# A change to a kernel

A Trainium2 kernel in raw Bass. Each change is traced through the code before it is run; then its result is given, and at the end why.

## The inputs

From the reference program:

~~~python
D_MODEL = 1024
BATCH = 1
SEQ = 256
DEPTH = 1
ATTN_HEADS = 8
ATTN_KV_GROUPS = 2
HEAD_DIM = 64
IDX_HEADS = 4
IDX_DIM = 64
TOPK_MAX = 256
Q_BLOCK = 128
NUM_BUCKETS = 32
MAX_DISTANCE = 128
HGRN_HEADS = 4
HGRN_DIM = 128
HGRN_CHUNK = 64
CONV_W = 512
CONV_K = 3
D_FF = 4 * D_MODEL
ATTN_W = ATTN_HEADS * HEAD_DIM
KV_W = ATTN_KV_GROUPS * HEAD_DIM
HGRN_W = HGRN_HEADS * HGRN_DIM
N_BRANCH = 3
EPS = 1e-6
SPLITS = (ATTN_W, KV_W, KV_W,
          IDX_HEADS * IDX_DIM, IDX_DIM, IDX_HEADS,
          HGRN_W, HGRN_W, HGRN_W, HGRN_W,
          CONV_W, CONV_W, CONV_W,
          N_BRANCH * D_MODEL)
D_IN_PROJ = sum(SPLITS)
DEPTH_2 = 2
CHUNK = 64
QBLOCK = 128
H_FOX = 8
H_CHK = 8
N_LEFT_CHUNKS = 8
BAND = (N_LEFT_CHUNKS + 1) * CHUNK
REL_CLIP = 256
N_REL = CHUNK - 1 + REL_CLIP + 1
FORGET_BIAS = 3.0
H_SB = 8
H_MLA = 8
Q_LORA = 384
KV_LORA = 256
NOPE_DIM = 64
ROPE_DIM = 32
V_DIM = 64
ROPE_THETA = 10000.0
D_FF_2 = 4 * D_MODEL
N_EVEN = (DEPTH_2 + 1) // 2
def setup_inputs(seed=0):
    out = dict(first_inputs(seed))
    for name, value in second_inputs(seed + 1).items():
        if name != "x":
            out[name + "_2"] = value
    return out
def setup_inputs(seed=0):
    import zlib
    import numpy as np
    out = dict(_drawn_inputs(seed))
    spreads = {}
    factors = {'q_norm_g': 8.0,
     'k_norm_g': 8.0,
     'hgrn_norm_g': 8.0,
     'ln_mlp_g': 3.003,
     'norm_mix_2': 2.672,
     'rel_bias_2': 4.986,
     'q_norm_2': 8.0,
     'kv_norm_2': 7.033}
    for name, (base, spread) in spreads.items():
        noise = np.random.default_rng([zlib.crc32(name.encode()), seed]).standard_normal(out[name].shape)
        drawn = base * np.exp(spread * noise) if base else spread * noise
        out[name] = __import__('jax').numpy.asarray(drawn.astype(out[name].dtype))
    for name, factor in factors.items():
        out[name] = (out[name] * factor).astype(out[name].dtype)
    return out
~~~

## The kernel

This version passes the check below. Parts that the changes do not touch are left out, as marked.

~~~python
from contextlib import ExitStack
import concourse.bass as bass
import numpy as np
from concourse import mybir
F32 = mybir.dt.float32
F32R = mybir.dt.float32r
I32 = mybir.dt.int32
ALU = mybir.AluOpType
ACT = mybir.ActivationFunctionType
AX = mybir.AxisListType
P = 128
S = 256
TT = S // P
# ... lines 14 to 16 left out
RAW = 4
# ... lines 18 to 28 left out
def plan():
# ... lines 30 to 42 left out
    for name, kind, cols in (("aq", "T", 512), ("akv", "T", 260), ("iqk", "F", 384), ("hf", "F", 512),
                             ("hq", "F", 512), ("hi", "T", 512), ("cc", "F", 512), ("ch", "F", 512),
                             ("cb", "F", 512), ("hg", "T", 512)):
        add(name, kind, cols, KT)
    for b in (2, 1, 0):
        add(f"g{b}0", "T", 512, KT)
        add(f"g{b}1", "T", 512, KT)
        add(f"u{b}0", "T", 512, 4)
        add(f"u{b}1", "T", 512, 4)
# ... lines 52 to 58 stand in the diff
    u += 8
    pair += 2
    mlp(1)
    for name, kind, cols, nkt in (("sq", "F", 512, KT), ("sk", "F", 512, KT), ("sv", "T", 512, KT),
                                  ("cq", "T", 384, KT), ("ckv", "T", 288, KT), ("uq0", "T", 512, 3),
                                  ("uq1", "T", 256, 3), ("kn", "T", 512, 2), ("vn", "T", 512, 2)):
        add(name, kind, cols, nkt)
    jobs["wob"] = dict(kind="O", u0=u, n=8, pair=pair % 2)
# ... lines 67 to 70 left out
JOBS, UNITS = plan()
C_ID, C_FLIP, C_TRI, C_ONE, C_NSUF, C_NONE, C_Z, C_CM, C_Z2, C_CK, C_ST, C_BD = (P * i for i in range(12))
C_OH = 12 * P
C_FREQ = C_OH + 384
C_BLK = C_FREQ + 16
# ... lines 76 to 82 stand in the diff
    _e = int(np.floor(np.log2(_rest))) - 7
    _part = float(np.floor(_rest / 2.0**_e) * 2.0**_e)
    TURN.append(_part)
    _rest -= _part
# ... lines 87 to 93 stand in the diff
        sems = {}
        def sem(name):
            if name not in sems:
                sems[name] = ctx.enter_context(nc.semaphore(name))
            return sems[name]
        raw = sb("raw", [P, RAW, UNIT])
# ... lines 100 to 105 left out
        cst = sb("cst", [P, N_CONST])
        sml = sb("sml", [P, N_SMALL])
        bm = sb("bm", [P, 8, 3 * P])
        stat = sb("stat", [P, 256])
        posi = sb("posi", [P, TT], I32)
        arena = sb("arena", [P, ARENA])
        ps = ctx.enter_context(nc.psum_tensor("ps", [P, 8, 512], F32))
        W0, W1, W2, W3 = 4, 5, 6, 7
        at = [0]
        def area(n, start=None):
            if start is not None:
                at[0] = start
            v = arena[:, at[0]:at[0] + n]
            at[0] += n
            assert at[0] <= ARENA, at[0]
            return v
        def c3(ap, **k):
            return ap.rearrange("p (a b) -> p a b", **k)
        def cs(col, n=P):
            return cst[:, col:col + n]
# ... lines 126 to 154 left out
        mixed = arena[:, 9 * 1024 + 512:9 * 1024 + 512 + 2048].rearrange("p (a b) -> p a b", a=TT)
# ... lines 156 to 162 left out
        imask = hF[:, 384:768]
        Hank = gate.rearrange("p a b -> p (a b)").rearrange("p (a b) -> p a b", a=8)
# ... lines 165 to 167 left out
        gbc = arena[:, 5120:6144]
        a2 = 4096
        fq = c3(area(1024, a2), a=4)
        fk = c3(area(1024), a=4)
        fv = c3(area(1024), a=TT)
        bq = c3(area(1024), a=4)
# ... lines 174 to 181 stand in the diff
        ckt = c3(area(576), a=TT)
        sq = c3(area(1024), a=4)
        sk = c3(area(1024), a=4)
# ... lines 185 to 195 left out
        rsB = kTd
# ... lines 197 to 202 left out
        st20 = stat[:, 8:28]
        rs20 = stat[:, 28:48]
        nt20 = stat[:, 48:68]
# ... lines 206 to 212 left out
        cnq = stat[:, 150:166]
        hdT = stat[:, 200:232]
        bias1 = stat[:, 255:256]
# ... lines 216 to 254 left out
        def _(sp):
            for t in range(TT):
                sp.dma_start(x[:, t, :], x_in[t * P:(t + 1) * P, :]).then_inc(sem(f"x_in{t}"), 16)
            sp.dma_start(cst[:, 0:P], const[:, 0:P]).then_inc(sem("id_in"), 16)
            sp.dma_start(sml[:], small).then_inc(sem("id_in"), 16)
# ... lines 260 to 270 stand in the diff
            for u in range(RAW):
                load(u, u)
            sp.dma_start(cst[:, P:N_CONST], const[:, P:N_CONST]).then_inc(sem("c_in"), 16)
            sp.dma_start(stat[0:32, 232:240], relb).then_inc(sem("relb_in"), 16)
            sp.dma_start(posi[:], pos).then_inc(sem("p_in"), 16)
            mid_mlp0 = JOBS["mlp0"]["u0"] // RAW * RAW + 60
# ... lines 277 to 283 stand in the diff
                for half in range(2):
                    sp.wait_ge(sem("y_out"), 2 * t + half + 1)
                    c = slice(half * 512, (half + 1) * 512)
                    sp.dma_start(out[t * P:(t + 1) * P, c], x[:, t, c]).then_inc(sem("stored"), 16)
            sp.wait_ge(sem("stored"), 16 * 2 * TT)
        @block.tensor
        def _(pe):
# ... lines 291 to 314 left out
            def unit(name, k, X, after=None, mid=None):
# ... lines 316 to 319 left out
                pe.wait_ge(sem("lo_done"), u + 1)
# ... lines 321 to 349 left out
            def tr(o, i, n=P):
                return pe.transpose(o, i, cst[0:n, C_ID:C_ID + n])
# ... lines 352 to 360 left out
            def turn_mixed(half):
                pe.wait_ge(sem("mixed"), 5 + half)
# ... lines 363 to 378 left out
            def att_logits(a, n, q, k):
                t = n // 4
                N = 8 * a + n
                if a == 2 and n in (0, 2):
                    pe.wait_ge(sem("evac_v"), 4 + n // 2)
# ... lines 384 to 468 left out
            seq = []
# ... lines 470 to 474 left out
            for u, (name, k, X) in enumerate(seq):
# ... lines 476 to 495 left out
                if u == 11:
                    pe.wait_ge(sem("evac"), evac_no["iqk"] + 1)
                    pe.wait_ge(sem("qk_T"), 1)
                    for t in range(TT):
                        w = P * (t + 1)
                        for h in range(4):
                            g = slice(64 * (h % 2), 64 * (h % 2) + 64)
# ... lines 503 to 517 stand in the diff
                        pe.wait_ge(sem("att_on"), 2)
                    hgrn((u - 38) // 3, (u - 38) % 3)
                if u == 51:
# ... lines 521 to 535 left out
            def mlp(i):
                base = JOBS[f"mlp{i}"]["u0"]
                def up(g, u, r=0):
                    if g < 2:
                        b = pair_free((f"mlp{i}", g))
                    else:
                        pe.wait_ge(sem("evac"), r * 2 + (evac_no[f"mlp{i}"] + g - 1))
                        b = 2 * ((pair_of[f"mlp{i}"] + g) % 2)
                    for k in range(4):
                        pe.wait_ge(sem("lo_done"), r * 16 + (u + k + 1))
# ... lines 546 to 551 left out
                def down(g, u, r=0):
                    pe.wait_ge(sem("m_lo"), r * 2 + (NG * i + g + 1))
                    for k in range(4):
                        pe.wait_ge(sem("lo_done"), r * 16 + (u + k + 1))
# ... lines 556 to 577 left out
            def out_unit(name, k, mid=None):
# ... lines 579 to 583 left out
                pe.wait_ge(sem("lo_done"), u + 1)
# ... lines 585 to 606 left out
            def mh_q(T):
                return lambda h, t: T[64 * (h % 2):64 * (h % 2) + 64, h // 2, t * P:(t + 1) * P]
            def mh_k(T):
                return lambda h, w: T[64 * (h % 2):64 * (h % 2) + 64, h // 2, 0:w]
            def mh_v(T):
                return lambda h, kt: T[:, kt, 64 * h:64 * h + 64]
            operands = {1: (mh_q(fq), mh_k(fk), mh_v(fv)), 2: (mh_q(bq), mh_k(bk), mh_v(bv)),
                        3: (lambda h, t: qTm[0:96, h, t * P:(t + 1) * P], lambda h, w: kTm[0:96, h, 0:w], mh_v(vnt))}
# ... lines 615 to 621 stand in the diff
                    if (a, n) == (3, -1):
                        pe.wait_ge(sem("ml_T"), 4)
# ... lines 624 to 654 stand in the diff
            for k in range(4):
                out_unit("woa", k, lambda: steps(steps_ab, len(seq) + k, 0))
                steps(steps_ab, len(seq) + k, 1)
# ... lines 658 to 669 left out
            def sb_scores(h):
# ... lines 671 to 675 left out
                pe.matmul(ps[:, b, S:S + P], sk[g, h // 2, P:S], sq[g, h // 2, P:S], start=False, stop=True,
                          skip_group_check=True)
# ... lines 678 to 680 left out
            def sb_sums(h):
# ... lines 682 to 686 left out
                pe.matmul(ps[:, b, S:S + P], cs(C_NSUF), n[:, S:S + P], start=False, stop=True,
                          skip_group_check=True).then_inc(sem("sb_r"), 1)
            def sb_values(h):
# ... lines 690 to 696 left out
                m = pe.matmul(ps[g, b, P:S], sv[:, 1, 64 * h:64 * h + 64], a[:, S:S + P], start=False, stop=True,
                              skip_group_check=True)
# ... lines 699 to 708 left out
            seq = [(n, k) for n in ("sq", "sk", "sv", "cq", "ckv", "uq0", "uq1", "kn", "vn")
                   for k in range(JOBS[n]["n"])]
            for u, (name, k) in enumerate(seq):
# ... lines 712 to 721 left out
                if u == 10:
                    pe.wait_ge(sem("evac_v"), evac_v_no["sk"])
                    sb_scores(0)
                if 11 <= u < 19:
                    h = u - 11
                    sb_sums(h)
                    if h == 1:
                        pe.wait_ge(sem("evac"), evac_no["sv"] + 1)
# ... lines 730 to 745 left out
            pe.wait_ge(sem("evac"), evac_no["kn"] + 1)
# ... lines 747 to 758 left out
        def _(act):
            link_no = [0]
            def link(i):
                link_no[0] += 1
                i.then_inc(sem("act_link"), 1)
                act.wait_ge(sem("act_link"), link_no[0])
            def hi(u, r=0):
                if u >= UNITS:
                    return
                act.wait_ge(sem(f"ld{u % RAW}"), r * (16 * 16 // RAW) + 16 * (u // RAW + 1))
                if u >= RING:
                    act.wait_ge(sem("used"), r * 16 + (u - RING + 1))
                act.activation(whi[:, u % RING, :], raw[:, u % RAW, :], ACT.Copy).then_inc(sem("hi_done"), 1)
            def evac(name, dst, func=ACT.Copy, scale=1.0, wait=None, rows=None):
                j = JOBS[name]
                b = 2 * pair_of[name]
                act.wait_ge(sem("used"), last_unit(name) + 1)
                for s, v in wait or ():
                    act.wait_ge(sem(s), v)
                if j["kind"] == "F":
                    n = j["cols"] // P
                    src = ps[:, b:b + 2, :].rearrange("p a (b c) -> p (a b) c", b=2)[:, 0:n, :]
                else:
                    src = ps[:, b:b + 2, 0:j["cols"]]
                if name == "kn":
                    src = src.rearrange("p t (h n) -> p t h n", h=8)
                if rows is not None:
                    act.wait_ge(sem("n_rs"), rows)
                    act.activation(dst[:, 0, :], src[:, 0, :], func, scale=rs[:, 0:1])
                    act.activation(dst[:, 1, :], src[:, 1, :], func, scale=rs[:, 1:2]).then_inc(sem("evac"), 1)
                    return
                act.activation(dst, src, func, scale=scale).then_inc(sem("evac"), 1)
# ... lines 791 to 808 left out
            def rsqrt(r, v, ready, count, signal):
                act.wait_ge(sem(ready), count)
                link(act.activation(r, v, ACT.Ln))
                act.activation(r, r, ACT.Exp, scale=-0.5).then_inc(sem(signal), 1)
            def att_step(a, n):
                def exps(n):
# ... lines 815 to 819 left out
                    for j, h in enumerate(PAIR_HEADS[n % 4]):
                        c = 8 * (n // 4) + h
                        m = act.activation(Pb[:, n % 2, j * w:(j + 1) * w], Lb[:, n % 2, j * w:(j + 1) * w], ACT.Exp,
                                           bias=nmx[:, c:c + 1], accum_out=sums[:, c:c + 1])
# ... lines 824 to 841 left out
            for t in range(TT):
                act.wait_ge(sem(f"x_in{t}"), 16)
# ... lines 844 to 854 left out
                "hf": (hz, ACT.Copy, 1.0, ()), "hq": (hqf, ACT.Copy, 1.0, ()),
                "hi": (hin, ACT.Copy, 1.0, ()), "cc": (ccT, ACT.Copy, 1.0, ()), "ch": (chT, ACT.Copy, 1.0, ()),
                "cb": (cbT, ACT.Copy, 1.0, ()), "hg": (hgt, ACT.Copy, 1.0, ()),
# ... lines 858 to 864 stand in the diff
                    L1[f"u{b}{half}"] = (up_e, ACT.Copy, 1.0, w)
            ends = {last_unit(n): n for n in L1}
            def hi_mixed(b):
                act.wait_ge(sem("mx_tr"), b + 1)
                at = mixed_at(2 * b)
                act.activation(Y8[0][:, at:at + 2, :], ps[:, W0 + b, :], ACT.Copy).then_inc(sem("mx_hi"), 1)
            for u in range(JOBS["wo0"]["u0"]):
# ... lines 872 to 877 left out
                if u in ends:
                    evac(ends[u], *L1[ends[u]])
                    if ends[u][0] == "g":
                        g = L1[ends[u]][0]
                        act.wait_ge(sem("evac"), evac_no[ends[u]] + 1)
                        link(act.activation(g, g, ACT.Ln, bias=bias1))
                        act.activation(g, g, ACT.Exp, scale=-1.0).then_inc(sem("g_ok"), 1)
                if u == 3:
                    act.wait_ge(sem("t5_ps"), 1)
                    act.activation(t5_row, ps[0:8, W0, 0:384], ACT.Copy).then_inc(sem("t5_row"), 1)
                    act.wait_ge(sem("t5_row"), 1)
                    act.dma_start(scratch[:, 0:384], t5_row).then_inc(sem("t5_out"), 16)
                if u == 6:
                    act.wait_ge(sem("t5_out"), 16)
                    act.dma_start(Hank, bass.AP(scratch.tensor, 0, [[1, P], [400, 8], [1, S]])).then_inc(sem("hank"), 16)
# ... lines 893 to 899 left out
                if u == 11:
                    for t in range(TT):
                        act.wait_ge(sem("idx"), t + 1)
                        b, w = (W2, P) if t == 0 else (W0, S)
                        act.activation((ir0 if t == 0 else ir1).rearrange("p (a b) c -> p a (b c)", a=2),
                                       ps[:, b:b + 2, 0:2 * w], ACT.Relu).then_inc(sem("idx_r"), 1)
                if u == 27:
                    act.wait_ge(sem("hg_e1"), 1)
                    link(act.activation(hE, hE, ACT.Exp))
                    act.activation(hE, hE, ACT.Ln, bias=bias1).then_inc(sem("hg_ln"), 1)
# ... lines 910 to 916 left out
                if u == 35:
                    act.activation(hE, hE, ACT.Exp, scale=-1.0)
                    act.activation(hX, hX, ACT.Exp, scale=-1.0).then_inc(sem("hg_e2"), 1)
# ... lines 920 to 931 left out
                if u == 51:
                    link(act.activation(hE, hgt.rearrange("p a b -> p (a b)"), ACT.Exp, scale=-1.0))
                    link(act.activation(hE, hE, ACT.Ln, bias=bias1))
                    act.activation(hE, hE, ACT.Exp, scale=-1.0).then_inc(sem("hg_sg"), 1)
# ... lines 936 to 951 left out
            def mlp(i):
                base = JOBS[f"mlp{i}"]["u0"]
                def up(g, u, r=0):
# ... lines 955 to 959 left out
                    act.activation(v, ps[:, b:b + 2, :].rearrange("p a b -> p (a b)"), ACT.Relu).then_inc(sem("evac"), 1)
                    act.wait_ge(sem("evac"), r * 2 + (evac_no[f"mlp{i}"] + g + 1))
# ... lines 962 to 985 left out
                    rsqrt(rs, nt, "n_v", i + 2, "n_r")
                else:
                    squares(6, 0)
# ... lines 989 to 995 stand in the diff
                for a, n in plan.get((u, part), ()):
                    att_step(a, n)
            for u in range(29):
                if u == 22:
                    y_hi(2, 0)
# ... lines 1001 to 1004 left out
                if u >= 22:
                    steps(steps_ab, u, 1)
# ... lines 1007 to 1017 stand in the diff
            norm(3, 0)
            norm(3, 1, base + 32 + LEAD)
            mlp(1)
            base = JOBS["sq"]["u0"]
            L3 = {"cq": cqt, "ckv": ckt, "sv": sv, "uq0": qtk[:, :, 0:512], "uq1": qtk[:, :, 512:768],
                  "kn": kfl.rearrange("p t (h n) -> p t h n", h=8)[:, :, :, 0:64], "vn": vnt}
            ends = {last_unit(n): n for n in L3}
            n3 = JOBS["wob"]["u0"] - base
            def sb_first(h):
# ... lines 1027 to 1029 left out
                act.activation(t, t, ACT.Ln, bias=bias1).then_inc(sem("sb_l"), 1)
            def sb_second(h):
                act.wait_ge(sem("sb_r"), h + 1)
                act.activation(sbt[:, h % 2, :], ps[:, W0 + h % 2, 0:384], ACT.Exp).then_inc(sem("sb_a"), 1)
# ... lines 1034 to 1036 left out
            def la_squares(c):
                src = (cqt, ckt[:, :, 0:256])[c]
                act.wait_ge(sem("evac"), evac_no[("cq", "ckv")[c]] + 1)
# ... lines 1040 to 1095 left out
        def _(pool):
# ... lines 1097 to 1101 left out
            pool.wait_ge(sem("evac"), evac_no["hi"] + 1)
# ... lines 1103 to 1111 left out
        def _(dve):
            link_no = [0]
            def link(i):
                link_no[0] += 1
                i.then_inc(sem("dve_link"), 1)
                dve.wait_ge(sem("dve_link"), link_no[0])
            def lo(u, r=0):
# ... lines 1119 to 1121 left out
                dve.tensor_tensor(wlo[:, u % RING, :], raw[:, u % RAW, :], whi[:, u % RING, :].bitcast(F32),
                                  ALU.subtract).then_inc(sem("lo_done"), 1)
# ... lines 1124 to 1152 left out
            def evac_v(name, dst, scale):
                dve.wait_ge(sem("used"), last_unit(name) + 1)
                b = 2 * pair_of[name]
                dve.scalar_tensor_tensor(dst, ps[:, b:b + 2, :].rearrange("p a (b c) -> p (a b) c", b=2), scale,
                                         rsB.unsqueeze(1).to_broadcast([P, 4, S]), ALU.mult,
                                         ALU.mult).then_inc(sem("evac_v"), 1)
            def evac_bank(name, dst, i):
                dve.wait_ge(sem("used"), JOBS[name]["u0"] + 2 * i + 2)
                dve.tensor_tensor(dst[:, 2 * i:2 * i + 2, :],
                                  ps[:, 2 * pair_of[name] + i, :].rearrange("p (b c) -> p b c", b=2),
                                  rsB.unsqueeze(1).to_broadcast([P, 2, S]), ALU.mult).then_inc(sem("evac_v"), 1)
# ... lines 1164 to 1226 left out
            def flat(v):
                return v.rearrange("p a b -> p (a b)")
            def mix(no):
# ... lines 1230 to 1234 left out
                dve.wait_ge(sem("evac"), evac_no[name] + 1)
                if no < 2:
                    dve.tensor_tensor(m, up_e, g, ALU.mult).then_inc(sem("mixed"), 1)
                else:
                    link(dve.tensor_tensor(up_t, up_e, g, ALU.mult))
                    dve.tensor_tensor(m, m, up_t, ALU.add).then_inc(sem("mixed"), 1)
            def lo_mixed(b):
                dve.wait_ge(sem("mx_hi"), b + 1)
# ... lines 1243 to 1248 stand in the diff
                    att_close(0, 1, y_tok)
                if u in steps_a:
                    att_step(0, steps_a[u], lambda h, t: bm[:, h, 0:P] if t == 0 else bm[:, h, P:3 * P])
# ... lines 1252 to 1260 left out
                if u == 7:
                    dve.wait_ge(sem("evac"), evac_no["akv"] + 1)
# ... lines 1263 to 1268 left out
                    dve.tensor_scalar(nt20, st20, 1.0 / 64, EPS, ALU.mult, ALU.add).then_inc(sem("qk_v"), 1)
# ... lines 1270 to 1278 left out
                if u == 12:
                    for t in range(TT):
                        dve.wait_ge(sem("idx_r"), t + 1)
# ... lines 1282 to 1290 left out
                    topk(1, u - 13)
                if u == 21:
                    link(dve.tensor_scalar(imask, isc, -2e38, NEG, ALU.is_gt, ALU.mult))
# ... lines 1294 to 1307 stand in the diff
                        dve.wait_ge(sem("evac"), evac_no["cb"] + 1)
                    conv_tap(u - 38)
                if u == 26:
                    dve.wait_ge(sem("evac"), evac_no["hq"] + 1)
                    dve.tensor_scalar(hE, flat(hz), -1.0, 30.0, ALU.mult, ALU.min).then_inc(sem("hg_e1"), 1)
                if u == 28:
                    dve.wait_ge(sem("hg_ln"), 1)
                    link(dve.scalar_tensor_tensor(hW, flat(hz), -1.0, hE, ALU.mult, ALU.max))
# ... lines 1316 to 1327 left out
                if u == 32:
                    end = c32[:, :, HB - 1:HB].to_broadcast([P, 32, HB])
                    dve.tensor_tensor(c3(hX, a=32), end, c32, ALU.subtract).then_inc(sem("hg_c"), 1)
# ... lines 1331 to 1334 left out
                if u == 37:
                    dve.tensor_tensor(hW, hW, flat(hz), ALU.mult)
                    dve.tensor_tensor(hX, hX, flat(hz), ALU.mult).then_inc(sem("hg_f"), 1)
# ... lines 1338 to 1361 left out
                if u == 43:
                    dve.wait_ge(sem("cv_hi"), 1)
                    dve.tensor_tensor(Y[1][:, 0, :, :], cv_y, Y[0][:, 0, :, :].bitcast(F32),
                                      ALU.subtract).then_inc(sem("y_lo"), 2)
                if u == 50:
# ... lines 1367 to 1369 left out
                    dve.tensor_scalar(nt20[:, 0:8], st20[:, 0:8], 1.0 / P, EPS, ALU.mult, ALU.add).then_inc(sem("hg_v"), 1)
# ... lines 1371 to 1384 left out
                if u == 53:
                    dve.tensor_tensor(hF, flat(o_all), hE, ALU.mult).then_inc(sem("hg_y"), 1)
# ... lines 1387 to 1394 left out
            def residual(r, half, bank, last, rows=False):
                for t in range(TT):
                    if t == 0:
                        dve.wait_ge(sem("acc"), 2 * r + half + 1)
                    else:
                        dve.wait_ge(sem("used"), last + 1)
# ... lines 1401 to 1421 left out
            def mlp(i):
                base = JOBS[f"mlp{i}"]["u0"]
                def up(g, r=0):
                    v = relu[:, g % 2, :]
                    dve.wait_ge(sem("evac"), r * 2 + (evac_no[f"mlp{i}"] + g + 1))
# ... lines 1427 to 1431 left out
                    dve.tensor_tensor(Y[1][:, g % 2, :, :], c3(sqr, a=4), Y[0][:, g % 2, :, :].bitcast(F32),
                                      ALU.subtract).then_inc(sem("m_lo"), 1)
# ... lines 1434 to 1448 left out
                for k in range(NG * 8 - 4, NG * 8 - 1):
                    lo(base + k + LEAD)
                    if k == NG * 8 - 3:
                        residual(2 * i + 1, 0, W0, base + k, True)
# ... lines 1453 to 1456 left out
                if i < 2:
                    lo_x(2 * i + 2, 2)
                    lo_x(2 * i + 2, 3)
                    lo(base + NG * 8 - 1 + LEAD)
                stats(2 * i + 2)
            mlp(0)
            base = JOBS["fq"]["u0"]
            causal = (cs(C_CM), cst[:, C_Z:C_Z + S])
            chunked = (cs(C_CK), cst[:, C_Z2:C_Z2 + S])
            bias_of = {1: lambda h, t: bm[:, h, 0:P] if t == 0 else bm[:, h, P:3 * P],
                       2: lambda h, t: bm2[:, h, 0:P] if t == 0 else bm2[:, h, P:3 * P],
                       3: lambda h, t: chunked[t]}
            def steps(plan, u, part):
# ... lines 1470 to 1473 left out
            for u in range(29):
# ... lines 1475 to 1481 left out
                if u != 23:
                    lo(base + u + LEAD - (u > 23))
                if u >= 22:
# ... lines 1485 to 1522 stand in the diff
            def close_out(name, r):
                p0, u0 = 2 * pair_of[name], JOBS[name]["u0"]
                for k in range(4, 7):
                    lo(u0 + k + LEAD)
                    if k == 5:
                        residual(r, 0, p0, u0 + 5)
# ... lines 1529 to 1540 left out
            def sb_first(h):
# ... lines 1542 to 1544 left out
                dve.tensor_scalar(sbt[:, h % 2, :], ps[:, W0 + h % 2, 0:384], 30.0, None, ALU.min).then_inc(sem("sb_m"), 1)
# ... lines 1546 to 1549 left out
            def sb_split(p):
                dve.wait_ge(sem("sb_hi"), p + 1)
                dve.tensor_tensor(Y[1][:, 0, p, :], ps[:, W2 + p % 2, 0:S], Y[0][:, 0, p, :].bitcast(F32),
                                  ALU.subtract).then_inc(sem("sb_lo"), 1)
# ... lines 1554 to 1563 left out
            for u in range(n3):
# ... lines 1565 to 1607 left out
                if u == 21:
                    dve.wait_ge(sem("ro_s"), 1)
                    dve.wait_ge(sem("evac"), evac_no["uq1"] + 1)
# ... lines 1611 to 1650 left out
def constants():
    i = np.arange(P)
    c = np.zeros((P, N_CONST), np.float32)
    def put(col, v):
        c[:, col:col + v.shape[1]] = v
    put(C_ID, np.eye(P))
    put(C_FLIP, np.eye(P)[::-1])
    put(C_TRI, i[:, None] <= i[None, :])
    put(C_ONE, np.ones((P, P)))
    put(C_NSUF, np.where(i[:, None] >= i[None, :], -1.0, 0.0))
    put(C_NONE, -np.ones((P, P)))
    put(C_CM, np.where(i[None, :] <= i[:, None], 0.0, NEG))
# ... lines 1663 to 1669 stand in the diff
    c[:32, C_OH:C_OH + 384] = np.arange(32)[:, None] == bucket[None, :]
    put(C_FREQ, np.broadcast_to(np.float32(10000.0) ** (-np.arange(16, dtype=np.float32) / np.float32(16)), (P, 16)))
    put(C_BLK, i[:, None] // HB == np.arange(4)[None, :])
    return c
def units_of(w, kind, kpu):
    k, cols = w.shape
    w = w.reshape(k // P, P, cols)
    if kind == "F":
# ... lines 1678 to 1684 left out
def layout(a):
# ... lines 1686 to 1688 left out
    ukv = a["w_ukv_2"][0].reshape(256, 8, 128)
    mats = {
        "aq": np.ascontiguousarray(w[:, 0:512].reshape(D, 2, 4, 64).transpose(0, 2, 1, 3)).reshape(D, 512),
        "akv": np.concatenate([w[:, 512:768], w[:, 1088:1092]], 1),
# ... lines 1693 to 1699 stand in the diff
        "kn": ukv[:, :, 0:64].reshape(256, 512), "vn": ukv[:, :, 64:128].reshape(256, 512),
        "wo0": a["w_out"][0][:, 0:512], "wo1": a["w_out"][0][:, 512:1024],
    }
# ... lines 1703 to 1726 left out
    stream = np.concatenate(parts)
    s = np.zeros((P, N_SMALL), np.float32)
    def column(col, v):
        v = v.reshape(-1, P).transpose()
        s[:, col:col + v.shape[1]] = v
# ... lines 1732 to 1735 left out
    column(G_Q, np.concatenate([a["q_norm_g"][0]] * 2))
    column(G_K, np.concatenate([a["k_norm_g"][0]] * 2))
    s[:, G_CONV:G_CONV + 12] = a["conv_w"][0].reshape(3, 4, P).transpose(2, 1, 0).reshape(P, 12)
# ... lines 1739 to 1747 stand in the diff
            "x_in": np.ascontiguousarray(a["x"][0])}
def kernel(**inputs):
    import concourse.bacc as bacc
    from concourse.bass_utils import run_bass_kernel_spmd
    nc = bacc.Bacc("TRN2", target_bir_lowering=False, num_devices=1, dynamic_dma_scratch_size=1024)
# ... lines 1753 to 1758 stand in the diff
    return r.results[0]["out"].reshape(1, S, D)
~~~

## The check

Each version is built for the chip and then run in the instruction-level simulator with its race detector on. The run must end, and the outputs must be finite and agree with the reference within bounds. A version can fail by a data race, a semaphore race, a deadlock, NaN or inf, wrong values, a read of memory that it has not written, or a refusal by the build. The simulator fills memory that was never written with NaN and refuses most reads of bytes that still belong to an earlier tile. The race detector takes semaphore waits and drains, with what follows from them, as order. Queue order serves between TensorE's matmuls and transposes, except in the row-tile case below; on another engine it does not order a compute instruction's write after an earlier compute instruction's read, whatever the distance. It also counts as data races, when nothing orders them, two engines on one PSUM bank and 32-partition quadrant, reads included; two matmuls from different row tiles of one tiling mode into one bank and quadrant; and two Pool instructions in which different Q7 cores both read or both write the same 16 partitions, the cores being counted from each operand's start partition. A wait on an engine's compute instruction covers its earlier compute instructions. Most reads of SBUF or PSUM bytes last written under another tensor's name are refused, padding included.

## Change 1, to the kernel above

~~~diff
--- before.py
+++ after.py
@@ -52,7 +52,7 @@
     add("wo0", "T", 512, KT)
     add("wo1", "T", 512, KT)
     mlp(0)
-    for name, kind, cols in (("fq", "F", 512), ("fa", "T", 8), ("fk", "F", 512), ("fv", "T", 512),
+    for name, kind, cols in (("fa", "F", 128), ("fq", "F", 512), ("fk", "F", 512), ("fv", "T", 512),
                              ("bv", "T", 512), ("bq", "F", 512), ("bk", "F", 512)):
         add(name, kind, cols, KT)
     jobs["woa"] = dict(kind="O", u0=u, n=8, pair=pair % 2)
@@ -76,7 +76,7 @@
 N_CONST = C_BLK + 4
 G_MIX, G_MLP, G_N2, G_M2 = 0, 8, 16, 32
 G_Q, G_K, G_CONV, G_CQ, G_CKV, G_H, G_BF = 48, 49, 50, 62, 65, 67, 195
-N_SMALL = 203
+N_SMALL = 196
 TURN = []
 _rest = 2 * np.pi
 for _ in range(4):
@@ -87,7 +87,7 @@
 TURN.append(float(_rest))
 MAGIC = 1.5 * 2.0**23
 ARENA = 20744
-def model(nc, stream, const, small, pos, relb, rb2, gfin, x_in, scratch, out):
+def model(nc, stream, const, small, pos, relb, rb2, gfin, x_in, scratch, decay, out):
     with ExitStack() as ctx:
         def sb(name, shape, dt=F32):
             return ctx.enter_context(nc.sbuf_tensor(name, shape, dt))
@@ -174,8 +174,11 @@
         bk = c3(area(1024), a=4)
         bv = c3(area(1024), a=TT)
         y2 = c3(area(1024), a=TT)
-        fa = c3(area(16), a=TT)
         assert at[0] < after_kvw
+        fa = arena[:, 3072:3328]
+        fz = arena[0:8, 3328:3584]
+        fe = arena[0:8, 3584:3840]
+        fsum = arena[0:8, 3840:4096]
         bm2 = arena[:, 0:3072].rearrange("p (a b) -> p a b", a=8)
         Hank2 = arena[:, 11288:11288 + 2048].rearrange("p (a b) -> p a b", a=8)
         cqt = c3(area(768, a2), a=TT)
@@ -260,11 +263,16 @@
             def load(slot, u):
                 sp.dma_start(raw[:, slot, :], stream[u, :, :]).then_inc(sem(f"ld{slot}"), 16)
             def loads(first, last):
+                for u in range(first, min(last, -(-first // RAW) * RAW)):
+                    sp.wait_ge(sem("lo_done"), u - RAW + 1)
+                    load(u % RAW, u)
+                first = min(last, -(-first // RAW) * RAW)
                 whole = (last - first) // RAW
-                with sp.Fori(0, whole) as r:
-                    for slot in range(RAW):
-                        sp.wait_ge(sem("lo_done"), r * RAW + (first + slot - RAW + 1))
-                        load(slot, r * RAW + (first + slot))
+                if whole:
+                    with sp.Fori(0, whole) as r:
+                        for slot in range(RAW):
+                            sp.wait_ge(sem("lo_done"), r * RAW + (first + slot - RAW + 1))
+                            load(slot, r * RAW + (first + slot))
                 for u in range(first + whole * RAW, last):
                     sp.wait_ge(sem("lo_done"), u - RAW + 1)
                     load(u % RAW, u)
@@ -277,7 +285,14 @@
             mid_mlp2 = JOBS["mlp2"]["u0"] // RAW * RAW + 32
             loads(RAW, mid_mlp0)
             sp.dma_start(Hank2, bass.AP(rb2.tensor, 0, [[1, P], [400, 8], [1, S]])).then_inc(sem("hank"), 16)
-            loads(mid_mlp0, mid_mlp2)
+            fox = JOBS["fa"]["u0"] // RAW * RAW
+            loads(mid_mlp0, fox + 16)
+            sp.wait_ge(sem("fx_sum"), 1)
+            sp.dma_start(decay, fsum).then_inc(sem("fx_out"), 16)
+            loads(fox + 16, fox + 18)
+            sp.wait_ge(sem("fx_out"), 16)
+            sp.dma_start(bm[:, :, P:3 * P], bass.AP(decay.tensor, 0, [[0, P], [S, 8], [1, S]])).then_inc(sem("fx_all"), 16)
+            loads(fox + 18, mid_mlp2)
             sp.dma_start(gbc, bass.AP(gfin.tensor, 0, [[0, P], [1, D]])).then_inc(sem("g_in"), 16)
             loads(mid_mlp2, UNITS)
             for t in range(TT):
@@ -503,15 +518,9 @@
                             o = ps[:, (W2 if t == 0 else W0) + h % 2, (h // 2) * w:(h // 2 + 1) * w]
                             m = pe.matmul(o, iqk[g, h // 2, t * P:(t + 1) * P], iqk[g, 2, 0:w], start=True, stop=True)
                         m.then_inc(sem("idx"), 1)
-                if u == 22:
-                    pe.wait_ge(sem("hank"), 16)
-                    pe.wait_ge(sem("idx_r"), 2)
-                    for g in range(4):
-                        pe.matmul(ps[:, W0 + g, :], cs(C_FLIP), Hank[:, 2 * g:2 * g + 2, :],
-                                  start=True, stop=True).then_inc(sem("bm_ps"), 1)
                 if u in steps_a:
                     if u == 23:
-                        pe.wait_ge(sem("bm_ok"), 1)
+                        pe.wait_ge(sem("idx_r"), 2)
                     att_step(0, steps_a[u], dsa_q, dsa_k, dsa_v)
                 if 38 <= u < 50:
                     if u == 38:
@@ -615,7 +624,7 @@
             def steps(plan, u, part):
                 for a, n in plan.get((u, part), ()):
                     if (a, n) == (1, -1):
-                        pe.wait_ge(sem("bm_ok"), 2)
+                        pe.wait_ge(sem("fx_q"), 1)
                         pe.wait_ge(sem("evac_v"), evac_v_no["fk"])
                     if (a, n) == (2, -1):
                         pe.wait_ge(sem("y_lo"), 8)
@@ -624,31 +633,17 @@
                     if n == 1:
                         pe.wait_ge(sem("evac"), evac_no[{1: "fv", 2: "bv", 3: "vn"}[a]] + 1)
                     att_step(a, n, *operands[a])
-            seq = [(n, k) for n in ("fq", "fa", "fk", "fv", "bv", "bq", "bk") for k in range(JOBS[n]["n"])]
+            seq = [(n, k) for n in ("fa", "fq", "fk", "fv", "bv", "bq", "bk") for k in range(JOBS[n]["n"])]
             for u, (name, k) in enumerate(seq):
                 unit(name, k, h_all, 2 if u == 0 else None, lambda: steps(steps_ab, u, 0))
                 steps(steps_ab, u, 1)
                 if u == 1:
                     spread_rs(1)
                 if u == 5:
-                    pe.wait_ge(sem("fx_n"), 1)
-                    pe.matmul(ps[:, W0, 0:8], cs(C_TRI), fa[:, 0, :], start=True, stop=True)
-                    pe.matmul(ps[:, W0, 8:16], cs(C_ONE), fa[:, 0, :], start=True, stop=False)
-                    pe.matmul(ps[:, W0, 8:16], cs(C_TRI), fa[:, 1, :], start=False, stop=True).then_inc(sem("fx_cn"), 1)
-                for h in range(2 * (u - 6), 2 * (u - 5)) if 6 <= u < 10 else ():
-                    b = W1 + h % 2
-                    if h >= 2:
-                        pe.wait_ge(sem("fx_bm"), h - 1)
-                    pe.matmul(ps[:, b, 0:S], fa[:, 0, h:h + 1].to_broadcast([P, P]), cst[:, C_TRI:C_TRI + S],
-                              start=True, stop=True)
-                    pe.matmul(ps[:, b, P:S], fa[:, 1, h:h + 1].to_broadcast([P, P]), cs(C_TRI),
-                              start=False, stop=True, skip_group_check=True).then_inc(sem("fx_bc"), 1)
-                if u == 11:
-                    pe.wait_ge(sem("fx_bm"), 8)
-                    pe.wait_ge(sem("hank"), 32)
-                    for g in range(4):
-                        pe.matmul(ps[:, W0 + g, :], cs(C_FLIP), Hank2[:, 2 * g:2 * g + 2, :],
-                                  start=True, stop=True).then_inc(sem("bm_ps"), 1)
+                    pe.wait_ge(sem("fx_sum"), 1)
+                    for t in range(TT):
+                        m = tr(ps[:, W0, 8 * t:8 * t + 8], fsum[:, t * P:(t + 1) * P], 8)
+                    m.then_inc(sem("fx_cn"), 1)
                 if u == 21:
                     pe.wait_ge(sem("att_on"), 4)
                     tok_to_feat(y2)
@@ -858,7 +853,7 @@
             }
             for i, b in enumerate((2, 1, 0)):
                 for half in range(2):
-                    w = (("bm_ps", 4),) if i == 0 else (("mixed", 2 * i),)
+                    w = (("bm_ok", 1),) if i == 0 else (("mixed", 2 * i),)
                     L1[f"g{b}{half}"] = (gate[:, :, half * 512:(half + 1) * 512], ACT.Exp, -1.0, w)
                     no = 2 * i + half
                     w = (("cv_y", 1),) if no == 0 else (("mixed", no),)
@@ -989,7 +984,7 @@
                     squares(6, 1)
                     rsqrt(rs, nt, "n_v", 4, "n_r")
             mlp(0)
-            L2 = {"fa": fa, "fv": fv, "bv": bv}
+            L2 = {"fa": fa.unsqueeze(1), "fv": fv, "bv": bv}
             ends = {last_unit(n): n for n in L2}
             base = JOBS["fq"]["u0"]
             def steps(plan, u, part):
@@ -1007,11 +1002,11 @@
                 if u == 17:
                     evac("bv", bv, rows=1)
                 if base + u in ends and u != 16:
-                    evac(ends[base + u], L2[ends[base + u]], rows=1)
-                if u == 4:
+                    evac(ends[base + u], L2[ends[base + u]], rows=1 if u else None)
+                if u == 2:
                     act.wait_ge(sem("fx_e"), 1)
-                    link(act.activation(nt20[:, 0:16], st20[:, 0:16], ACT.Exp))
-                    act.activation(nt20[:, 0:16], nt20[:, 0:16], ACT.Ln, bias=bias1).then_inc(sem("fx_ln"), 1)
+                    link(act.activation(fe, fe, ACT.Exp))
+                    act.activation(fe, fe, ACT.Ln, bias=bias1[0:8]).then_inc(sem("fx_ln"), 1)
             y_hi(3, 1)
             for u in range(29, 32):
                 hi(base + u + LEAD)
@@ -1243,6 +1238,8 @@
                 at = mixed_at(2 * b)
                 dve.tensor_tensor(Y8[1][:, at:at + 2, :], c3(ps[:, W0 + b, :], a=2),
                                   Y8[0][:, at:at + 2, :].bitcast(F32), ALU.subtract).then_inc(sem("mx_lo"), 1)
+            def turned_keys(t, n):
+                return t[:, :, n - 1::-1] if n == t.shape[2] else t[:, :, 0:n][:, :, ::-1]
             c32 = c3(hE, a=32)
             for u in range(JOBS["wo0"]["u0"]):
                 if u == 37:
@@ -1294,14 +1291,12 @@
                     dve.tensor_tensor(imask[:, 0:P], imask[:, 0:P], cs(C_CM), ALU.add)
                     link(dve.tensor_tensor(imask[:, S:S + P], imask[:, S:S + P], cs(C_CM), ALU.add))
                 if u == 22:
-                    for g in range(4):
-                        dve.wait_ge(sem("bm_ps"), g + 1)
-                        b2 = ps[:, W0 + g, :].rearrange("p (a b) -> p a b", a=2)
-                        dve.tensor_tensor(bm[:, 2 * g:2 * g + 2, 0:P], b2[:, :, P:S],
-                                          imask[:, 0:P].unsqueeze(1).to_broadcast([P, 2, P]), ALU.add)
-                        m = dve.tensor_tensor(bm[:, 2 * g:2 * g + 2, P:3 * P], b2,
-                                              imask[:, P:3 * P].unsqueeze(1).to_broadcast([P, 2, S]), ALU.add)
-                    m.then_inc(sem("bm_ok"), 1)
+                    dve.wait_ge(sem("hank"), 16)
+                    dve.tensor_tensor(bm[:, :, 0:P], turned_keys(Hank, P),
+                                      imask[:, 0:P].unsqueeze(1).to_broadcast([P, 8, P]), ALU.add)
+                    dve.tensor_tensor(bm[:, :, P:3 * P], turned_keys(Hank, S),
+                                      imask[:, P:3 * P].unsqueeze(1).to_broadcast([P, 8, S]),
+                                      ALU.add).then_inc(sem("bm_ok"), 1)
                     dve.wait_ge(sem("bm_ok"), 1)
                 if 38 <= u < 42:
                     if u == 38:
@@ -1485,38 +1480,39 @@
                     steps(steps_ab, u, 1)
                 if u == 1:
                     keep_rsB(1)
-                if u in (3, 8, 20):
-                    evac_v(*{3: ("fq", fq, 0.125), 8: ("fk", fk, 1.0), 20: ("bq", bq, 0.125)}[u])
+                if u in (4, 8, 20):
+                    evac_v(*{4: ("fq", fq, 0.125), 8: ("fk", fk, 1.0), 20: ("bq", bq, 0.125)}[u])
                 if u in (22, 24):
                     evac_bank("bk", bk, (u - 22) // 2)
-                if u == 4:
+                if u == 2:
                     dve.wait_ge(sem("evac"), evac_no["fa"] + 1)
-                    link(dve.tensor_tensor(fa, fa, sml[:, G_BF:G_BF + 8].unsqueeze(1).to_broadcast([P, TT, 8]), ALU.add))
-                    f = flat(fa)
-                    dve.tensor_scalar(st20[:, 0:16], f, -1.0, 30.0, ALU.mult, ALU.min).then_inc(sem("fx_e"), 1)
+                    link(dve.tensor_tensor(fz, fa[0:8, :], rsB[0:8, :], ALU.mult))
+                    link(dve.tensor_scalar(fz, fz, sml[0:8, G_BF:G_BF + 1], None, ALU.add))
+                    dve.tensor_scalar(fe, fz, -1.0, 30.0, ALU.mult, ALU.min).then_inc(sem("fx_e"), 1)
+                if u == 3:
                     dve.wait_ge(sem("fx_ln"), 1)
-                    dve.scalar_tensor_tensor(f, f, -1.0, nt20[:, 0:16], ALU.mult, ALU.max).then_inc(sem("fx_n"), 1)
+                    link(dve.scalar_tensor_tensor(fz, fz, -1.0, fe, ALU.mult, ALU.max))
+                    dve.tensor_tensor_scan(fsum, bias1[0:8].to_broadcast([8, S]), fz, 0.0, ALU.mult,
+                                           ALU.add).then_inc(sem("fx_sum"), 1)
                 if u == 5:
+                    dve.wait_ge(sem("hank"), 32)
+                    dve.tensor_tensor(bm2[:, :, 0:P], turned_keys(Hank2, P),
+                                      chunked[0].unsqueeze(1).to_broadcast([P, 8, P]), ALU.add)
+                if u == 6:
                     dve.wait_ge(sem("fx_cn"), 1)
-                    link(dve.tensor_copy(cnq, ps[:, W0, 0:16]))
-                for h in range(2 * (u - 6), 2 * (u - 5)) if 6 <= u < 10 else ():
-                    b = W1 + h % 2
-                    dve.wait_ge(sem("fx_bc"), h + 1)
-                    dve.scalar_tensor_tensor(bm[:, h, 0:P], ps[:, b, 0:P], cnq[:, h:h + 1], causal[0],
+                    dve.tensor_copy(cnq, ps[:, W0, 0:16]).then_inc(sem("fx_q"), 1)
+                    dve.wait_ge(sem("fx_q"), 1)
+                    dve.tensor_tensor(bm2[:, :, P:3 * P], turned_keys(Hank2, S),
+                                      chunked[1].unsqueeze(1).to_broadcast([P, 8, S]), ALU.add)
+                for h in range(2 * (u - 8), 2 * (u - 7)) if 8 <= u < 12 else ():
+                    if h == 0:
+                        dve.wait_ge(sem("fx_all"), 16)
+                    dve.scalar_tensor_tensor(bm[:, h, 0:P], bm[:, h, P:2 * P], cnq[:, h:h + 1], causal[0],
                                              ALU.subtract, ALU.add)
-                    dve.scalar_tensor_tensor(bm[:, h, P:3 * P], ps[:, b, 0:S], cnq[:, 8 + h:9 + h], causal[1],
-                                             ALU.subtract, ALU.add).then_inc(sem("fx_bm"), 1)
-                if u == 11:
-                    dve.wait_ge(sem("fx_bm"), 8)
-                    for g in range(4):
-                        dve.wait_ge(sem("bm_ps"), 4 + g + 1)
-                        b2 = ps[:, W0 + g, :].rearrange("p (a b) -> p a b", a=2)
-                        dve.tensor_tensor(bm2[:, 2 * g:2 * g + 2, 0:P], b2[:, :, P:S],
-                                          chunked[0].unsqueeze(1).to_broadcast([P, 2, P]), ALU.add)
-                        m = dve.tensor_tensor(bm2[:, 2 * g:2 * g + 2, P:3 * P], b2,
-                                              chunked[1].unsqueeze(1).to_broadcast([P, 2, S]), ALU.add)
-                    m.then_inc(sem("bm_ok"), 1)
-                    dve.wait_ge(sem("bm_ok"), 2)
+                    m = dve.scalar_tensor_tensor(bm[:, h, P:3 * P], bm[:, h, P:3 * P], cnq[:, 8 + h:9 + h], causal[1],
+                                                 ALU.subtract, ALU.add)
+                    if h == 7:
+                        link(m)
             att_close(2, 1, y2)
             y_lo(3, 1)
             lo(base + 28 + LEAD)
@@ -1663,7 +1659,7 @@
     put(C_CK, np.where(i[None, :] // 64 <= i[:, None] // 64, 0.0, NEG))
     put(C_ST, np.where(i[:, None] < i[None, :], 0.0, NEG))
     put(C_BD, (i[:, None] // HB == i[None, :] // HB) & (i[:, None] <= i[None, :]))
-    dist = np.maximum(255 - np.arange(384), 0)
+    dist = np.maximum(np.arange(384) - 127, 0)
     far = 16 + (np.log(np.maximum(dist, 1).astype(np.float32) / np.float32(16)) / np.float32(np.log(8.0))
                 * np.float32(16)).astype(np.int32)
     bucket = np.where(dist < 16, dist, np.minimum(far, 31))
@@ -1693,7 +1689,7 @@
         "iqk": np.concatenate([w[:, 768:1088], w[:, 1024:1088]], 1),
         "hq": w[:, 1092:1604], "hf": w[:, 1604:2116], "hi": w[:, 2116:2628], "hg": w[:, 2628:3140],
         "cb": w[:, 3140:3652], "cc": w[:, 3652:4164], "ch": w[:, 4164:4676],
-        "fq": b[:, 0:512], "fk": b[:, 512:1024], "fv": b[:, 1024:1536], "fa": b[:, 1536:1544],
+        "fq": b[:, 0:512], "fk": b[:, 512:1024], "fv": b[:, 1024:1536], "fa": np.pad(b[:, 1536:1544], ((0, 0), (0, 120))),
         "bq": b[:, 1544:2056], "bk": b[:, 2056:2568], "bv": b[:, 2568:3080],
         "sq": c[:, 0:512], "sk": c[:, 512:1024], "sv": c[:, 1024:1536], "cq": c[:, 1536:1920],
         "ckv": c[:, 1920:2208], "uq0": a["w_uq_2"][0][:, 0:512], "uq1": a["w_uq_2"][0][:, 512:768],
@@ -1739,9 +1735,9 @@
     column(G_CQ, a["q_norm_2"])
     column(G_CKV, a["kv_norm_2"])
     s[:, G_H:G_H + P] = a["hgrn_norm_g"]
-    s[:, G_BF:G_BF + 8] = a["b_forget_2"]
+    s[0:8, G_BF] = a["b_forget_2"].reshape(8)
     rb2 = np.zeros((8, 400), np.float32)
-    rb2[:, 0:319] = a["rel_bias_2"][0][:, 318::-1]
+    rb2[:, 64:383] = a["rel_bias_2"][0][:, 0:319]
     return {"stream": stream, "const": constants(), "small": s,
             "pos": np.ascontiguousarray(a["positions_2"].reshape(TT, P).transpose()),
             "relb": np.ascontiguousarray(a["rel_bias"]), "rb2": rb2, "gfin": np.ascontiguousarray(a["norm_final_2"]),
@@ -1753,6 +1749,7 @@
     arrays = layout({k: np.asarray(v) for k, v in inputs.items()})
     args = [nc.dram_tensor(k, v.shape, mybir.dt.from_np(v.dtype), kind="ExternalInput").ap() for k, v in arrays.items()]
     args.append(nc.dram_tensor("scratch", (8, 400), F32).ap())
+    args.append(nc.dram_tensor("decay", (8, S), F32).ap())
     args.append(nc.dram_tensor("out", (S, D), F32, kind="ExternalOutput").ap())
     model(nc, *args)
     r = run_bass_kernel_spmd(nc, [arrays], core_ids=[0])
~~~

### Trace

1. The diff, hunk by hunk.
 - Plan: `fa` becomes kind "F", 128 columns, and moves ahead of `fq`.
 - Constants and signature: `N_SMALL` 196, new DRAM `decay`.
 - Arena: `fa` (3072:3328), and on partitions 0-7 `fz`, `fe`, `fsum` (to 4096).
 - SP: `loads` gains an unaligned prefix; waits on `fx_sum` and `fx_out`, stores `decay`, broadcasts it into `bm[:, :, P:3 * P]` (`fx_all`).
 - PE: the flip matmuls of `Hank` and `Hank2` go; `fx_q` replaces `bm_ok` 2; seq starts with `fa`; two transposes go into bank W0.
 - ACT: `g2*` evacs wait on `bm_ok`; `L2` takes `fa.unsqueeze(1)`; `rows=1 if u else None`; softplus moves from u 4 to u 2.
 - DVE: `turned_keys`, reversed reads of `Hank`/`Hank2`, a scan, and `bm` built in place.
 - Host: reversed `dist`, padded `fa`, shifted `rb2`, one `G_BF` column.

2. Bias geometry. `Hank[p, h, s]` is `scratch[h, p+s]`. For n = 256, `turned_keys` reads s = 255-k, index p+255-k, and `dist` = index-127 = (128+p)-k, the distance of the second query tile. For n = 128 the index is p+127-k, so `dist` is p-k. For `rb2`, index p+255-k holds rel_bias entry p+191-k. Formerly the flip gave `rb2[127-p+s]` = entry 318-(127-p+s) = p+191-s, the same. The largest index is 127+255 = 382, inside 384 and 400. Values agree.

3. Layer 1 order. PE's removed `hank` wait moves to DVE: `dve.wait_ge(sem("hank"), 16)`. PE's `idx_r` wait moves to u == 23. The `g2*` evacs overwrite `gate`, where `Hank` lies; their wait `("bm_ok", 1)` is raised by DVE's second add, and a wait on an engine's compute instruction covers its earlier compute instructions, so both reads are finished. The reversed step is -1, which the Trainium skill's VectorE page allows for as a unit step. Closed.

4. `loads`. First call, first = 4: the aligned first is 4, no prefix, and the Fori runs as before. `loads(fox + 16, fox + 18)`: no prefix, whole = 0, two tail loads. `loads(fox + 18, mid_mlp2)`: prefix units fox+18 and fox+19, then aligned at fox+20. Slots follow u % RAW throughout. Closed.

5. Where does the second layer's loop start? The old schedule gives unit counts: `fq` was evacuated at u == 3 (units 0-3), `fa` at 4, `fk` at 8, then `fv` 9-12, `bv` 13-16, `bq` 17-20, `bk` 21-24. In the new order `fa` is unit 0, `fq` 1-4, `fk` 5-8. The new constants (`evac_v` of `fq` at u == 4, `rows=1 if u else None` for `fa` at u 0) all count from `fa`. The ACT base is a context line, though, unchanged: `base = JOBS["fq"]["u0"]`. DVE has the same line after `mlp(0)`, also untouched. With F the first unit of `fa`, base is now F+1, where the loop needs F. The body of `add` is left out, but `fa` has units of its own in `seq`, and the SP hunk itself names `JOBS["fa"]["u0"]` as the start.

6. What does ACT then do with `fa`? `ends = {last_unit(n): n for n in L2}` holds F for `fa`. The loop tests `if base + u in ends and u != 16`. Trips: u 0 tests F+1, u 1 tests F+2, u 2 tests F+3; the last, u 28, tests F+29. F is never tested, so `evac("fa", ...)` is never issued. The next key met is the last unit of `fv`, F+12, at u == 11.

7. Who waits for it? DVE at u == 2: `dve.wait_ge(sem("evac"), evac_no["fa"] + 1)`. The `evac_no` table is left out; by its uses it numbers evacuations, with `fa` following those of `mlp0`. So one increment after mlp0's is needed. ACT's next `evac` increment is at its u == 11. Before that ACT at u == 2 executes `act.wait_ge(sem("fx_e"), 1)`. The only printed increment of `fx_e` is DVE's `dve.tensor_scalar(fe, fz, ...)`, behind the `evac` wait. ACT waits for DVE's `fx_e`; DVE waits for an `evac` that ACT would issue nine trips later. PE then stops at u == 5 on `fx_sum`, and SP on `fx_sum` too. Nothing breaks the cycle.

8. Could another instruction raise `evac` in time? The printed increments sit in `evac` and in mlp's `up`. In the 29-trip loop the other call is `evac("bv", bv, rows=1)` at u == 17, also past u == 2. No printed line supplies it.

9. Other effects of the shifted base: hi and lo in this loop start at F+1+LEAD, so unit F+LEAD is skipped while mlp0 ends on F-1+LEAD. PE's count for that unit would be met by a neighbour's increment and the slot would hold old weights. That would give wrong values, but later than the stop at u == 2, or bring an earlier stop. The writes of ring slots are still held by `used`.

10. The `bm` build at u 8 to 11. For each h, one DVE instruction reads `bm[:, h, P:2 * P]` and the next writes `bm[:, h, P:3 * P]`. Only h == 7 has a `link`, and it follows the write. Queue order on DVE does not order a write after an earlier read, so this is an unordered pair, eight times. It lies behind `fx_all`, which is never raised here because `fx_sum` never comes.

11. The remaining new operands. `fz`: the `fe` instruction reads it, and the overwrite waits on `fx_ln`, which follows `fx_e`; ordered. The scan gives running sums of softplus(-z), and the difference key minus query matches the old TRI products. The `fa` evac shape would be [P, 1, 256] against one 128-column block. `fx_cn` comes after both transposes. These close.

12. Ranking: the cycle of steps 6-7 is met at the third trip of the second layer's first loop on any schedule. The `bm` race of step 10 would be found only later, and the skipped unit does not report before the stop. The forecast is a hang: ACT on `fx_e`, DVE on `evac`.

Verdict before the run: it deadlocks (chance of passing: 3 in 100).

### Result

The version deadlocked.

~~~text
DeadlockException: Deadlock detected!
simulate(): machine quiescent with 19 timeline(s) still parked — deadlock:
  core 0 I-2795: parked on SemWait { wait: SyncWait { sync_type: semaphore, id: 123, ant_name: Some("evac"), wait_mode: sem_ge_imm, wait_value: Some(31), wait_reg: None }, receive_overhead_ns: 12 }
  core 0 I-6450: parked on SemWait { wait: SyncWait { sync_type: semaphore, id: 198, ant_name: Some("fx_e"), wait_mode: sem_ge_imm, wait_value: Some(1), wait_reg: None }, receive_overhead_ns: 8 }
  core 0 I-8232: parked on SemWait { wait: SyncWait { sync_type: semaphore, id: 178, ant_name: Some("hi_done"), wait_mode: sem_ge_imm, wait_value: Some(156), wait_reg: None }, receive_overhead_ns: 7 }
[cut]
~~~

## Trying a fix

Steps 5 to 7 found it. The `fx_e` 1 line is ACT's wait. `evac` 31 is likely PE's wait for `fa`'s banks; `hi_done` 156 is likely DVE's `lo`, one short through step 9's skipped unit, before its `evac` wait. The list is cut. Step 10's `bm` race is mended too.

~~~diff
--- before.py
+++ after.py
@@ -987,5 +987,5 @@
             L2 = {"fa": fa.unsqueeze(1), "fv": fv, "bv": bv}
             ends = {last_unit(n): n for n in L2}
-            base = JOBS["fq"]["u0"]
+            base = JOBS["fa"]["u0"]
             def steps(plan, u, part):
                 for a, n in plan.get((u, part), ()):
@@ -1456,5 +1456,5 @@
                 stats(2 * i + 2)
             mlp(0)
-            base = JOBS["fq"]["u0"]
+            base = JOBS["fa"]["u0"]
             causal = (cs(C_CM), cst[:, C_Z:C_Z + S])
             chunked = (cs(C_CK), cst[:, C_Z2:C_Z2 + S])
@@ -1508,6 +1508,6 @@
                     if h == 0:
                         dve.wait_ge(sem("fx_all"), 16)
-                    dve.scalar_tensor_tensor(bm[:, h, 0:P], bm[:, h, P:2 * P], cnq[:, h:h + 1], causal[0],
-                                             ALU.subtract, ALU.add)
+                    link(dve.scalar_tensor_tensor(bm[:, h, 0:P], bm[:, h, P:2 * P], cnq[:, h:h + 1], causal[0],
+                                                  ALU.subtract, ALU.add))
                     m = dve.scalar_tensor_tensor(bm[:, h, P:3 * P], bm[:, h, P:3 * P], cnq[:, 8 + h:9 + h], causal[1],
                                                  ALU.subtract, ALU.add)
~~~

With `base` at `fa`'s unit, ACT issues the `fa` evacuation at u == 0, DVE can then raise `fx_e`, and no unit is skipped by `hi` or `lo`. Each `link` puts the write of `bm[:, h, P:3 * P]` after the read. The risks are left-out lines: whether `keep_rsB` orders `rsB` before the new read at u == 2, and whether arena columns 3072 to 4095 are free then. A pass is more likely than not. Chance of passing: 76 in 100.

The patched version passed the check.

The run confirms that the three edits together pass the check; the patched version was not run on a chip. The patch cures the hang and keeps the whole change. No run tested the `link` hunk alone. It waits once per head, where one wait per trip, after both heads' reads, would do. Assigning the `evac` and `hi_done` lines to PE and DVE guessed at left-out lines.

## Why change 1 failed

The rule comes from the code: a wait needs an increment that can still be reached. Before the change `fq` was the first job, so a base taken from it matched the first trip. A chip would hang too; the Trainium skill's page on debugging hangs lists unsatisfiable semaphore waits as a cause.

For `bm` the check's rule decides: DVE's queue does not order a write after an earlier read. Formerly both instructions read PSUM and only wrote `bm`.

The trace in hindsight. The forecast of a deadlock was right. Steps 5 and 6 decided it.

Step 7's "PE then stops at u == 5 on `fx_sum`" is likely false: the id order puts PE on `evac` 31, before that wait. Step 7's "DVE waits for an `evac`" and step 12's "DVE on `evac`" are likely false too: the `hi_done` wait stands earlier in the same trip, a stop that step 9 left as "or bring an earlier stop". So step 12's "the skipped unit does not report before the stop" is likely false as well: DVE's stop is that unit's missing count. Step 12's "The cycle of steps 6-7 is met at the third trip" is likely false in the same way: the cycle met there is ACT on `fx_e` and DVE on `hi_done`, whose next increment ACT would issue only in its next trip. Step 7's "SP on `fx_sum` too" is unsupported: with DVE's `lo` stopped at u == 2, SP may park earlier, on `lo_done` in `loads(mid_mlp0, fox + 16)`.

Step 8 names the other call site rightly but is incomplete: the `ends` call would also match `bv`'s last unit F+16 at u == 15, besides the call at u == 17. Both lie past u == 2, so its conclusion holds.

Steps 5, 7 and 9 partly rested on left-out lines. The race of step 10 was never reached in the failing version; the patched version lacks it, because a `link` now follows each read of `bm[:, h, P:2 * P]`.

To carry over. When a job is moved to the front of a list, check on every engine each base taken from the former first job, since loop constants, evacuation lookups and prefetch counts all hang on it.
